# Pooling mixer, then gated three-branch attention with memory keys

A Trainium2 kernel in Tile, and a series of changes to it. Each change is traced through the code, then its result is given.

The kernel streams every weight matrix through a `Stream`: `sync` loads a piece into one of three `raw` slots (nine in the stream `mod`), most pieces are split into high and low parts, and `mm3` forms each of their products from three matmuls. Keyed pieces of `w_mod` go to `gemv` and are summed on VectorE into accumulators such as `sacc` and `gacc`. The projections use PSUM banks `m0` to `m3`, some of them `s0` to `s3`, while generators queued by `aside` advance at a fractional rate through `step`, so that pooling, normalisation and the `attend` units are emitted between projection matmuls. Each `attend` unit normalises and transposes `qk`, runs scores, probabilities and value products in stages `s0`, `s2` and `s4`, and multiplies the result into `ur`. Tile orders reads and writes and hands out slots by tag, most tags of `a3` and every PSUM tag having a single slot.

## The inputs

The reference program's inputs, by name, type and shape:

~~~text
x: float32 [1, 512, 2048]
c: float32 [1, 2048]
w_mod: float32 [1, 2048, 6144]
b_mod: float32 [1, 6144]
pool_w_in: float32 [1, 2048, 4096]
pool_w_grp: float32 [1, 4, 512, 512]
pool_scale: float32 [1, 2048]
pool_w_out: float32 [1, 2048, 2048]
gla_w_in: float32 [0, 2048, 6144]
gla_fwd_w1: float32 [0, 2048, 16]
gla_fwd_w2: float32 [0, 16, 1024]
gla_fwd_b: float32 [0, 1024]
gla_bwd_w1: float32 [0, 2048, 16]
gla_bwd_w2: float32 [0, 16, 1024]
gla_bwd_b: float32 [0, 1024]
gla_norm_g: float32 [0, 512]
gla_w_out: float32 [0, 2048, 2048]
attn_w_in: float32 [0, 2048, 5120]
attn_q_norm_g: float32 [0, 128]
attn_k_norm_g: float32 [0, 128]
attn_w_out: float32 [0, 2048, 2048]
final_norm_g: float32 [2048]
mem_2: float32 [1, 256, 2048]
norm_gain_2: float32 [1, 2048]
mem_norm_gain_2: float32 [1, 2048]
w_in_2: float32 [1, 2048, 12300]
b_forget_2: float32 [1, 12]
q_gain_a_2: float32 [1, 64]
k_gain_a_2: float32 [1, 64]
sinks_a_2: float32 [1, 12]
q_gain_b_2: float32 [1, 64]
k_gain_b_2: float32 [1, 64]
q_gain_c_2: float32 [1, 128]
k_gain_c_2: float32 [1, 128]
w_mem_kv_2: float32 [1, 2048, 1024]
w_branch_a_2: float32 [1, 768, 2048]
w_branch_b_2: float32 [1, 768, 2048]
w_branch_c_2: float32 [1, 512, 2048]
w_out_2: float32 [1, 2048, 2048]
~~~

## The kernel

This version passes the check below. Parts that the changes do not touch are left out, as marked.

~~~python
import numpy as np
from contextlib import ExitStack
import concourse.bass as bass
import concourse.tile as tile
from concourse import mybir
F32 = mybir.dt.float32
F32R = mybir.dt.float32r
AF = mybir.ActivationFunctionType
ALU = mybir.AluOpType
AX = mybir.AxisListType
PSUM = bass.MemoryType.PSUM
P = 128
D = 2048
T = 512
NT = T // P
NK = D // P
MEM = 256
EPS = 1e-6
NEG = -1e30
POOL_WINDOWS = (2, 4, 8, 16)
SLOPES = [float(v) for v in np.exp2(np.float32(-8.0) * np.arange(1, 13, dtype=np.float32) / np.float32(12))]
R_BMOD, R_C, R_PS, R_NG, R_MG, R_QA, R_KA, R_QB, R_KB, R_QC, R_KC = 0, 48, 64, 80, 96, 112, 113, 114, 115, 116, 117
NROWS = 118
QA, KA, VA, ZA, QB, KB, VB, ZB, FB, GL = 0, 768, 1024, 1280, 2048, 2816, 3584, 4352, 5120, 6156
class Stream:
    def __init__(self, nc, plan, raw, hl, bufs, ahead):
        self.nc, self.plan, self.hlp = nc, plan, hl
        self.raw, self.bufs, self.out = raw, bufs, 0
        self.ahead = ahead
        self.nd = self.ns = 0
        self.raws, self.ready, self.queue = {}, [], []
        self.gemv = None
        self.more, self.made = None, 0
    def lend(self, pool):
        self.more, self.ahead = pool, self.ahead + 2
    def give_back(self):
        self.more, self.ahead = None, self.ahead - 2
    def _dma(self):
        pool, w, row0, kc, n, segs, key = self.plan[self.nd]
        raw = self.raw.tile([P, 1024], F32, tag="raw", name="raw")
        v = raw[:, : kc * n].rearrange("p (j n) -> p j n", n=n)
        for c0, m, d0 in segs:
            src = w[row0 : row0 + kc * P, c0 : c0 + m].rearrange("(j p) n -> p j n", p=P)
            self.nc.sync.dma_start(v[:, :, d0 : d0 + m], src)
        self.raws[self.nd] = v
        self.out += 1
        self.nd += 1
    def pump(self):
        while self.nd < len(self.plan) and self.out < self.bufs:
            self._dma()
    def _piece(self):
# ... lines 52 to 64 left out
        if key is None:
# ... lines 66 to 68 left out
            hi = hlp.tile([P, 512], F32R, tag="whi", name="whi")
            lo = hlp.tile([P, 512], F32R, tag="wlo", name="wlo")
# ... lines 71 to 73 left out
            self.nc.vector.tensor_tensor(out=l3, in0=v, in1=h3.bitcast(F32), op=ALU.subtract)
            self.ready.append((h3, l3))
        else:
            self.gemv(key, v)
# ... lines 78 to 81 left out
    def whole(self):
        self.pump()
        self.ns += 1
        return self.raws.pop(self.ns - 1)
    def done(self):
        self.out -= 1
        self.pump()
    def fill(self, n):
        while len(self.ready) < n and self._piece():
            pass
    def take(self, n=1):
        self.fill(n + self.ahead)
        r, self.ready = self.ready[:n], self.ready[n:]
        return r
def build(tc, nc, x, vecs, bgate, fg, sinks, bforget, w_mod, w_pin, w_grp, w_pout, mem, w_in, w_kv,
          w_ba, w_bb, w_bc, w_out, ident, tri, dmask, rel, csel, edge, out):
    es = ExitStack()
    with es:
        _build(es, tc, nc, x, vecs, bgate, fg, sinks, bforget, w_mod, w_pin, w_grp, w_pout, mem, w_in, w_kv,
               w_ba, w_bb, w_bc, w_out, ident, tri, dmask, rel, csel, edge, out)
def _build(es, tc, nc, x, vecs, bgate, fg, sinks, bforget, w_mod, w_pin, w_grp, w_pout, mem, w_in, w_kv,
           w_ba, w_bb, w_bc, w_out, ident, tri, dmask, rel, csel, edge, out):
    V, S, PE = nc.vector, nc.scalar, nc.tensor
    mult, add, sub, vmax, vmin = ALU.mult, ALU.add, ALU.subtract, ALU.max, ALU.min
    def r32(ap):
        return ap.bitcast(F32)
    plan = []
    def ent(w, kp, segs, n=512, kc=2, pool="S", key=None, row0=None):
        plan.append((pool, w, kp * kc * P if row0 is None else row0, kc, n, segs, key))
    for kp in range(8):
        for c in range(2):
            ent(w_kv, kp, [(512 * c, 512, 0)])
    shifts = [(k, c) for k in range(NK) for c in range(2)]
    def plan_shift(n):
        for k, c in shifts[:n]:
            ent(w_mod, 0, [(1024 * c, 1024, 0)], n=1024, kc=1, row0=k * P, key=("s", c, k))
        del shifts[:n]
    for kp in range(8):
        ent(w_pin, kp, [(0, 512, 0)])
        ent(w_pin, kp, [(512, 384, 0)], n=384)
        plan_shift((0, 0, 1, 1, 2, 2, 2, 2)[kp])
    for r in range(2):
        ent(w_pin, 0, [(896, 128, 0)], n=128, kc=8, row0=1024 * r)
        plan_shift(1)
    GRP = {2: {2: (0, 0), 5: (0, 1)}, 3: {2: (1, 0), 5: (1, 1)}, 4: {3: (2, 0), 6: (2, 1)}, 5: {3: (3, 0), 6: (3, 1)}}
    def plan_group(w, segs, n=512, grp={}, gate=None, shift=None):
        for kp in range(8):
            if gate is not None:
                ent(w_mod, kp, [(4096 + 512 * gate, 512, 0)], key=("g", gate, kp))
            ent(w, kp, segs, n=n)
            plan_shift(shift[kp] if shift else 0)
            if kp in grp:
                ent(w_grp, 0, [(0, 512, 0)], row0=512 * grp[kp][0] + 256 * grp[kp][1])
    for g in range(2, 8):
        plan_group(w_pin, [(512 * g, 512, 0)], grp=GRP.get(g, {}), shift={2: (2, 1, 1, 1, 2, 1, 1, 1), 3: (2, 1, 2, 1, 2, 1, 1, 0)}.get(g))
    for cg in range(4):
        plan_group(w_pout, [(512 * cg, 512, 0)], gate=cg)
    CG = [(5120, 346), (5466, 346), (5812, 344)]
    for c0, n in CG:
        plan_group(w_in, [(c0, n, 0)], n=n)
    for a in range(2):
        plan_group(w_in, [(QA + 384 * a, 384, 0), (KA + 128 * a, 128, 384)])
        plan_group(w_in, [(VA + 128 * a, 128, 0), (ZA + 384 * a, 384, 128)])
    for b in range(3):
        plan_group(w_in, [(QB + 256 * b, 256, 0), (KB + 256 * b, 256, 256)])
        plan_group(w_in, [(VB + 256 * b, 256, 0), (ZB + 256 * b, 256, 256)])
    BR = [(w_ba, 0, 3), (w_bb, 6, 3), (w_bc, 12, 2)]
    def plan_branch(cg, i):
        w, _, npair = BR[i]
        for kp in range(npair):
            ent(w, kp, [(512 * cg, 512, 0)])
    for cg in range(4):
        for i in range(3):
            plan_group(w_in, [(GL + 2048 * i + 512 * cg, 512, 0)])
        for i in range(3):
            plan_branch(cg, i)
    for cg in range(4):
        plan_group(w_out, [(512 * cg, 512, 0)])
    mod_plan = [("G", w_mod, j2 * 256, 2, 512, [(2048 + 512 * q, 512, 0)], ("h", q, j2)) for q in range(4) for j2 in range(8)]
    base = es.enter_context(tc.tile_pool(name="base", bufs=1))
    rawp = es.enter_context(tc.tile_pool(name="rawp", bufs=3))
    hlp = es.enter_context(tc.tile_pool(name="hlp", bufs=4))
    psp = es.enter_context(tc.tile_pool(name="psp", bufs=1, space=PSUM))
    drp = es.enter_context(tc.tile_pool(name="drp", bufs=1, space=bass.MemoryType.DRAM))
    xg_d = drp.tile([T, D], F32, name="xg_d")
    idf = base.tile([P, P], F32, name="idf")
    cols = base.tile([P, NROWS], F32, name="cols")
    gains = base.tile([P, 4], F32, name="gains")
    ones = base.tile([P, P], F32, name="ones")
    csil = base.tile([P, NK], F32, name="csil")
    r12 = base.tile([P, NT], F32, name="r12")
    r1 = base.tile([P, NT], F32, name="r1")
    st2 = base.tile([P, 2, 4, NT], F32, name="st2")
    def bank(tag, name=None):
        return psp.tile([P, 512], F32, tag=tag, name=name or tag)
# ... lines 177 to 179 left out
    def advance(lane=0):
        side = lanes[lane]
        while side:
            try:
                next(side[0][0])
                return
            except StopIteration:
                side.pop(0)
    def step():
        for lane, side in enumerate(lanes):
            if side:
                credit[lane] += side[0][1]
                while side and credit[lane] >= 1:
                    credit[lane] -= 1
                    advance(lane)
    def drain(lane=0):
        while lanes[lane]:
            advance(lane)
    def aside(gen, rate=1.0, lane=0):
        lanes[lane].append((gen, rate))
    def mm(ps, lhsT, rhs, start=False, stop=False):
        PE.matmul(ps, lhsT=lhsT, rhs=rhs, start=start, stop=stop)
    def mm3(ps, sh, sl, mh, ml, start, stop):
        mm(ps, sh, mh, start=start)
        mm(ps, sh, ml)
        mm(ps, sl, mh, stop=stop)
# ... lines 206 to 226 left out
    def chan_tile(banks, k0, ah, al, first, last, evac=None):
        def one(ps, b, k, wh, wl, start, stop):
            c = slice(b * P, (b + 1) * P)
            mm3(ps, wh[:, c], wl[:, c], ah[k], al[k], start, stop)
        tile_steps(banks, k0, one, first, last, evac)
    def tok_tile(banks, k0, ah, al, first, last, n=512, evac=None):
        def one(ps, b, k, wh, wl, start, stop):
            c = slice(b * P, (b + 1) * P)
            mm3(ps[:, :n], ah[k][:, c], al[k][:, c], wh[:, :n], wl[:, :n], start, stop)
        tile_steps(banks, k0, one, first, last, evac)
    def rsqrt(pool, y, ss, inv, n):
        a = pool.tile([P, n], F32, tag="rs_a", name="rs_a", bufs=2)
        t = pool.tile([P, n], F32, tag="rs_t", name="rs_t", bufs=2)
        V.tensor_scalar(out=a, in0=ss, scalar1=inv, scalar2=EPS, op0=mult, op1=add)
        S.activation(t, a, AF.Sqrt)
        V.reciprocal(y, t)
        V.tensor_tensor(out=t, in0=y, in1=y, op=mult)
        V.tensor_tensor(out=t, in0=t, in1=a, op=mult)
        V.tensor_scalar(out=t, in0=t, scalar1=-0.5, scalar2=1.5, op0=mult, op1=add)
        V.tensor_tensor(out=y, in0=y, in1=t, op=mult)
    M4 = ["m0", "m1", "m2", "m3"]
    S4 = ["s0", "s1", "s2", "s3"]
    kvp = ExitStack()
    kvpool = kvp.enter_context(tc.tile_pool(name="kvp", bufs=1))
    mkv = kvpool.tile([P, 2, 1024], F32, name="mkv")
    yhs = ExitStack()
    yhp = yhs.enter_context(tc.tile_pool(name="yhp", bufs=1))
    xq = [yhp.tile([P, 4, T], F32, tag=f"yh{q}", name=f"xq{q}") for q in range(4)]
    xnT = [xq[k // 4][:, k % 4, :] for k in range(NK)]
    st.lend(yhs.enter_context(tc.tile_pool(name="hlx", bufs=2)))
    sacc = [yhp.tile([P, 1024], F32, tag=f"sacc{c}", name=f"sacc{c}") for c in range(2)]
    def shift_part(c, k, v):
        w, v = csil[:, k : k + 1], v[:, 0, :]
        if k == 0:
            V.tensor_scalar(out=sacc[c], in0=v, scalar1=w, scalar2=None, op0=mult)
        else:
            V.scalar_tensor_tensor(out=sacc[c], in0=v, scalar=w, in1=sacc[c], op0=mult, op1=add)
    p0 = ExitStack()
    a0 = p0.enter_context(tc.tile_pool(name="a0", bufs=1))
    mod = Stream(nc, mod_plan, p0.enter_context(tc.tile_pool(name="gp", bufs=9)), None, 9, 0)
    rows = a0.tile([P, P], F32, name="rows")
    def nat(w, i, q, tag):
        t = base.tile([P, T], F32, tag=tag, name="nat")
        nc.sync.dma_start(t, w[i * P : (i + 1) * P, q * T : (q + 1) * T])
        return t
    nc.sync.dma_start(rows[:NROWS, :], vecs)
    nc.sync.dma_start(idf, ident)
    mems = [[nat(mem, i, 0, f"h_h{4 * i}")] for i in range(2)]
    st.pump()
    for q in range(1, 4):
        for i in range(2):
            mems[i].append(nat(mem, i, q, f"h_h{4 * i + q}"))
    V.memset(ones, 1.0)
    b = bank("s3")
    PE.transpose(b[:, :NROWS], rows[:NROWS, :], idf[:NROWS, :NROWS])
    V.tensor_copy(cols, b[:, :NROWS])
    nb = [0]
    def next_bank():
        nb[0] += 1
        return bank(S4[nb[0] % 3])
    memt = []
    def mem_pair(cp):
        b = next_bank()
        m = a0.tile([P, 2, MEM], F32, tag="memt", name="memt", bufs=4)
        for c in range(2):
            k = 2 * cp + c
            for i in range(2):
                PE.transpose(b[:, c * MEM + i * P : c * MEM + (i + 1) * P], mems[i][k // 4][:, (k % 4) * P : (k % 4 + 1) * P], idf)
        for c in range(2):
            k = 2 * cp + c
            S.activation(m[:, c, :], b[:, c * MEM : (c + 1) * MEM], AF.Copy, scale=cols[:, R_MG + k : R_MG + k + 1])
            memt.append(m[:, c, :])
    mem_pair(0)
    S.activation(csil, cols[:, R_C : R_C + NK], AF.Silu)
    bsc1 = a0.tile([P, NK], F32, name="bsc1")
    V.tensor_scalar(out=bsc1, in0=cols[:, R_BMOD + 16 : R_BMOD + 32], scalar1=1.0, scalar2=None, op0=add)
    for i, (r, d) in enumerate(((R_QA, 64), (R_QB, 64), (R_QC, 128))):
        V.tensor_scalar(out=gains[:, i : i + 1], in0=cols[:, r : r + 1], scalar1=float(np.float32(d) ** np.float32(-0.5)),
                        scalar2=None, op0=mult)
    mem_pair(1)
    ssq = a0.tile([P, 6, 4], F32, name="ssq")
    ssx = a0.tile([P, 6], F32, name="ssx")
    rx = a0.tile([P, 6], F32, name="rx")
    xts = [[] for _ in range(NT)]
    def squares(ts, i):
        for q, t in enumerate(ts):
            junk = a0.tile([P, T], F32, tag="junk", name="junk")
            S.activation(junk, t, AF.Square, accum_out=ssq[:, i, q : q + 1])
            if q % 2:
                yield
# ... lines 317 to 333 left out
    def mem_scales():
        for i in range(2):
            yield from squares(mems[i], 4 + i)
        V.tensor_reduce(out=ssx[:, 4:6], in_=ssq[:, 4:6, :], axis=AX.X, op=add)
        rsqrt(a0, rx[:, 4:6], ssx[:, 4:6], 1.0 / D, 2)
# ... lines 339 to 342 left out
    def gemv(key, v):
# ... lines 344 to 347 left out
        if j2 == 0:
            accs[g] = [a0.tile([P, 512], F32, tag=f"acc{e}", name="acc", bufs=2) for e in range(2)]
# ... lines 350 to 356 left out
    def col_sums(g):
        for q in range(4):
            for e in range(2):
                mm(colb[:, 4 * g + q : 4 * g + q + 1], accs[g][e][:, q * P : (q + 1) * P], ones[:, 0:1], start=e == 0, stop=e == 1)
    def make_xs(k):
        scl = a0.tile([P, 1], F32, tag="scl", name="scl", bufs=4)
        V.tensor_tensor(out=scl, in0=colb[:, k : k + 1], in1=bsc1[:, k : k + 1], op=add)
        S.activation(xnT[k], xnT[k], AF.Copy, scale=scl)
        S.copy(h_h[k], xnT[k])
# ... lines 366 to 387 left out
    def ev_mem(c):
        def ev(i, ps):
            V.tensor_scalar(out=mkv[:, i, c * 512 : (c + 1) * 512], in0=ps, scalar1=rx[:, 4 + i : 5 + i], scalar2=None, op0=mult)
        return ev
    def pace(rate):
        lanes[1][0] = (lanes[1][0][0], rate)
    for kp in range(8):
        if kp < 6:
            mem_pair(kp + 2)
        for c in range(2):
# ... lines 398 to 408 left out
            if i == 12:
                drain()
                pace(0.8)
                h_h.extend(base.tile([P, T], F32R, tag=f"h_h{k}", name=f"h_h{k}") for k in range(NK))
                h_l.extend(base.tile([P, T], F32R, tag=f"h_l{k}", name=f"h_l{k}") for k in range(NK))
# ... lines 414 to 434 left out
    yp = ys.enter_context(tc.tile_pool(name="yp", bufs=1))
    yr = [yp.tile([P, T], F32, tag=f"yl{k}", name=f"yr{k}") for k in range(NK)]
    y_h, y_l = [None] * NK, [None] * NK
    p1 = ExitStack()
    a1 = p1.enter_context(tc.tile_pool(name="a1", bufs=1))
    ups = [a1.tile([P, 4, 528], F32, name=f"up{i}") for i in range(2)]
    edg = a1.tile([P, 4, 2, 8], F32, name="edg")
# ... lines 442 to 445 left out
    def evac_u(g):
        def ev(b, ps):
            S.copy(ups[g % 2][:, b, 8:520], ps)
        return ev
    def pooled(i, cp, ph, pl):
# ... lines 451 to 453 left out
        while span < w:
            n = T + w - 2 * span
            t = a1.tile([P, 2, 528], F32, tag=f"tr{span % 3}", name="tr", bufs=1)
# ... lines 457 to 466 left out
        praw = a1.tile([P, 2, T], F32, tag="praw", name="praw")
# ... lines 468 to 474 left out
    def new_pool(i, cp):
        ph = a1.tile([P, 2, T], F32R, tag="ph", name="ph")
        pl = a1.tile([P, 2, T], F32R, tag="pl", name="pl")
        aside(pooled(i, cp, ph, pl), 0.5)
        return [ph[:, c, :] for c in range(2)], [pl[:, c, :] for c in range(2)]
    def grp_tile(i, cp, pool):
        drain()
        if cp == 0:
            grp_banks[i] = [bank(t) for t in S4]
        chan_tile(grp_banks[i], 0, pool[0], pool[1], cp == 0, cp == 1)
    def grp_out(i):
        for ct in range(4):
            k = 4 * i + ct
            S.activation(yr[k], grp_banks[i][ct], AF.Copy, scale=cols[:, R_PS + k : R_PS + k + 1])
            yield
    def evac_g(g):
        yh = yhp.tile([P, 4, T], F32R, tag=f"yh{g}", name=f"y_h{g}")
        sgs = []
        def ev(b, ps):
            if b % 2 == 0:
                two = yhp.tile([P, 2, T], F32, tag=f"sacc{b // 2}", name="sg")
                sgs.extend((two[:, 0, :], two[:, 1, :]))
            S.activation(sgs[b], ps, AF.Silu)
            if b == 3:
                aside(y_out(), 0.3)
        def y_out():
            for b in range(5):
# ... lines 502 to 505 left out
                if b:
                    y_l[k - 1] = yp.tile([P, T], F32R, tag=f"yl{k - 1}", name=f"y_l{k - 1}")
# ... lines 508 to 513 left out
    pool = [None]
    def pool_loop(evac, grp={}, before=None):
        banks = [bank(t) for t in M4]
        for kp in range(8):
# ... lines 518 to 527 left out
    shf = a1.tile([P, NK], F32, name="shf")
    shifted = [0]
    def add_shift():
        for k in range(NK + 1):
            if k < NK:
                S.activation(xnT[k], xnT[k], AF.Identity, bias=shf[:, k : k + 1])
                S.copy(h_h[k], xnT[k])
            if k:
                V.tensor_tensor(out=h_l[k - 1], in0=xnT[k - 1], in1=r32(h_h[k - 1]), op=sub)
                shifted[0] += 1
            yield
    gacc = {}
    def gate_part(cg, kp, v):
        if kp == 0:
            gacc[cg] = yp.tile([P, 512], F32, tag="gacc", name="gacc", bufs=2)
        for j in range(2):
            k = 2 * kp + j
            if k == 0:
                V.tensor_scalar(out=gacc[cg], in0=v[:, j, :], scalar1=csil[:, k : k + 1], scalar2=None, op0=mult)
            else:
                V.scalar_tensor_tensor(out=gacc[cg], in0=v[:, j, :], scalar=csil[:, k : k + 1], in1=gacc[cg], op0=mult, op1=add)
# ... lines 549 to 557 left out
    def begin_shift(kp):
        if kp < 7:
            return
        drain()
        sb = bank("s3", "shb")
        for k in range(NK):
            mm(sb[:, k : k + 1], sacc[k // 8][:, (k % 8) * P : (k % 8 + 1) * P], ones[:, 0:1], start=True, stop=True)
        V.tensor_tensor(out=shf, in0=sb[:, 0:NK], in1=cols[:, R_BMOD : R_BMOD + NK], op=add)
        aside(add_shift(), 0.5, 1)
    pool_loop(evac_u(2), grp=GRP[2])
    def after_shift(kp):
        while shifted[0] <= 2 * kp + 1:
            advance(1)
# ... lines 571 to 580 left out
    a2 = p2.enter_context(tc.tile_pool(name="a2", bufs=1))
    fgr = a2.tile([P, D], F32, name="fgr")
    nc.sync.dma_start(fgr, fg.partition_broadcast(P))
    bgr = a2.tile([P, D], F32, name="bgr")
    nc.sync.dma_start(bgr, bgate.partition_broadcast(P))
    def new_x(cg, ts, xrs, xgs):
        for tt in range(NT + 1):
            if tt < NT:
                V.tensor_tensor(out=xrs[tt], in0=ts[tt], in1=xrs[tt], op=add)
                xgs.append(a2.tile([P, 512], F32, tag=f"xg{tt}", name="xg"))
                V.tensor_tensor(out=xgs[tt], in0=xrs[tt], in1=fgr[:, cg * 512 : (cg + 1) * 512], op=mult)
            if tt:
                S.activation(ts[tt - 1], xrs[tt - 1], AF.Square, accum_out=st2[:, 0, cg, tt - 1 : tt])
                S.activation(ts[tt - 1], xgs[tt - 1], AF.Square, accum_out=st2[:, 1, cg, tt - 1 : tt])
            yield
# ... lines 596 to 609 left out
    def row_scales():
        ssum = a2.tile([P, 2, NT], F32, name="ssum")
        for q in range(2):
            V.tensor_tensor(out=ssum[:, q, :], in0=st2[:, q, 0, :], in1=st2[:, q, 1, :], op=add)
            for cg in (2, 3):
                V.tensor_tensor(out=ssum[:, q, :], in0=ssum[:, q, :], in1=st2[:, q, cg, :], op=add)
        rsqrt(a2, r1, ssum[:, 0, :], 1.0 / D, NT)
        V.tensor_tensor(out=ssum[:, 1, :], in0=ssum[:, 1, :], in1=r1, op=mult)
        V.tensor_tensor(out=ssum[:, 1, :], in0=ssum[:, 1, :], in1=r1, op=mult)
        rsqrt(a2, r12, ssum[:, 1, :], 1.0 / D, NT)
        V.tensor_tensor(out=r12, in0=r12, in1=r1, op=mult)
        yield
    for cg in range(4):
# ... lines 623 to 625 left out
        grow = a2.tile([P, 512], F32, tag="grow", name="grow", bufs=2)
        ts = []
        def ev(tt, ps, cg=cg, grow=grow, ts=ts, xrs=xrs, xgs=xgs):
            t = a2.tile([P, 512], F32, tag=f"t{tt}", name="t")
            V.tensor_tensor(out=t, in0=ps, in1=grow, op=mult)
            ts.append(t)
            if tt == NT - 1:
                aside(new_x(cg, ts, xrs, xgs), 0.3)
        for kp in range(0 if cg else 6, 8):
            if cg == 3 and kp == 4:
                st.give_back()
            if kp == 6:
                drain()
                for tt in range(NT):
                    if tt % 2 == 0:
                        two = yhp.tile([P, 2, T], F32, tag=f"sacc{tt // 2}", name="xr")
# ... lines 642 to 660 left out
    uraw_p = us.enter_context(tc.tile_pool(name="uraw", bufs=1))
    ur = [uraw_p.tile([P, T], F32, tag=f"ur{k}", name=f"ur{k}") for k in range(NK)]
    p3 = ExitStack()
    a3 = p3.enter_context(tc.tile_pool(name="a3", bufs=1))
    idr = a3.tile([P, P], F32R, name="idr")
    S.copy(idr, idf)
    dmf = a3.tile([P, P], F32, name="dmf")
    nc.sync.dma_start(dmf, dmask)
    dmr = a3.tile([P, P], F32R, name="dmr")
    S.copy(dmr, dmf)
    rels = a3.tile([P, 256], F32, name="rels")
    nc.sync.dma_start(rels, rel)
    csl = a3.tile([P, 12], F32, name="csl")
    nc.sync.dma_start(csl, csel)
    snk = a3.tile([P, 12], F32, name="snk")
    nc.sync.dma_start(snk, sinks.partition_broadcast(P))
    bfg = a3.tile([P, 12], F32, name="bfg")
    nc.sync.dma_start(bfg, bforget.partition_broadcast(P))
    def new_qk():
        return a3.tile([P, NT, 524], F32, tag="qk", name="qk")
    def new_vz():
        return a3.tile([P, NT, 512], F32, tag="vz", name="vz")
    def scaled(i, dst, src, tt):
        if i % 2:
            S.activation(dst, src, AF.Copy, scale=r12[:, tt : tt + 1])
        else:
            V.tensor_scalar(out=dst, in0=src, scalar1=r12[:, tt : tt + 1], scalar2=None, op0=mult)
    def head_norm(t, c0, nh, d, k0=None, kdup=None, beside=()):
        w = nh * d
        nt = t.shape[1]
        ss = a3.tile([P, nt, nh], F32, tag="hss", name="hss", bufs=2)
        rr = a3.tile([P, nt, nh], F32, tag="hrr", name="hrr", bufs=2)
        for tt in range(nt):
            sq = a3.tile([P, 512], F32, tag="sq", name="sq")
            S.activation(sq[:, :w], t[:, tt, c0 : c0 + w], AF.Square)
            V.tensor_reduce(out=ss[:, tt, :], in_=sq[:, :w].rearrange("p (h d) -> p h d", d=d), axis=AX.X, op=add)
            next(beside, None) if beside else None
            yield
# ... lines 699 to 701 left out
        for tt in range(nt):
            nq = nh if kdup is None else k0
            v = t[:, tt, c0 : c0 + nq * d].rearrange("p (h d) -> p h d", d=d)
            V.tensor_tensor(out=v, in0=v, in1=rr[:, tt, :nq].unsqueeze(2).to_broadcast([P, nq, d]), op=mult)
            if kdup is not None:
                nk = nh - k0
                kv = t[:, tt, c0 + nq * d : c0 + w].rearrange("p (h d) -> p h d", d=d)
                for e in range(2):
                    V.tensor_tensor(out=kdup[tt][:, :, e, :], in0=kv, in1=rr[:, tt, k0:].unsqueeze(2).to_broadcast([P, nk, d]), op=mult)
            yield
    nside = [0]
    def transp_split(srcs, hi, lo, gain):
        b = bank(S4[2 + nside[0] % 2])
        nside[0] += 1
        for i, s in enumerate(srcs):
            PE.transpose(b[:, i * P : (i + 1) * P], s, idf)
        n = len(srcs) * P
        S.activation(hi, b[:, :n], AF.Copy, scale=gain)
        V.scalar_tensor_tensor(out=lo, in0=b[:, :n], scalar=gain, in1=r32(hi), op0=mult, op1=sub)
    def transp_stack(srcs, outs, gain, keys):
        b = bank(S4[2 + nside[0] % 2])
        nside[0] += 1
        for i, s in enumerate(srcs):
            PE.transpose(b[:, i * P : (i + 1) * P], s, idf)
        fresh = not both
        if fresh:
            both[:] = [a3.tile([P, 1280], F32R, tag=t, name=t) for t in ("pth", "ptl")]
        c = slice(0, T) if fresh else slice(T, 2 * T)
        hi, lo = both[0][:, c], both[1][:, c]
        S.activation(hi, b, AF.Copy, scale=gain)
        V.scalar_tensor_tensor(out=lo, in0=b, scalar=gain, in1=r32(hi), op0=mult, op1=sub)
        if not fresh:
            both.clear()
        for e in range(2):
            r, o = slice(64 * e, 64 * e + 64), slice(64 - 64 * e, 128 - 64 * e)
            if keys:
                for w in (r, o):
                    nc.gpsimd.dma_start(outs[e][0][w, :], hi[r, :])
                    nc.gpsimd.dma_start(outs[e][1][w, :], lo[r, :])
            else:
                nc.gpsimd.dma_start(outs[e][0][r, :], hi[r, :])
                nc.gpsimd.dma_start(outs[e][0][o, :], lo[r, :])
        yield
    both = []
    qk12 = a3.tile([P, 12, T], F32R, name="qk12")
    qkh, qkl = qk12[:, 0:6, :], qk12[:, 6:12, :]
    vhl = a3.tile([P, 2048], F32R, name="vhl")
    mov = a3.tile([P, T], F32R, name="mov")
    ct2 = a3.tile([P, T], F32R, name="ct2")
    def forget(qk):
        lf = a3.tile([P, 512], F32, tag="pt", name="lf", bufs=2).rearrange("p (t h) -> p t h", t=NT)
        trs = a3.tile([P, T], F32, tag="sq", name="trs")
        nc.sync.dma_start(trs, tri)
        V.memset(lf, 0.0)
        xl = a3.tile([P, NT, 12], F32, name="xl")
        el = a3.tile([P, NT, 12], F32, name="el")
        V.tensor_tensor(out=xl, in0=qk[:, :, 0:12], in1=bfg.unsqueeze(1).to_broadcast([P, NT, 12]), op=add)
        S.activation(el, xl, AF.Abs)
        S.activation(el, el, AF.Exp, scale=-1.0)
        wl = a3.tile([P, NT, 12], F32, name="wl")
        fl = a3.tile([P, NT, 12], F32, name="fl")
        V.tensor_scalar(out=wl, in0=el, scalar1=1.0, scalar2=None, op0=add)
        V.scalar_tensor_tensor(out=fl, in0=wl, scalar=-1.0, in1=el, op0=add, op1=sub)
        S.activation(el, wl, AF.Ln)
        yield
        yield
        V.reciprocal(wl, wl)
        V.tensor_tensor(out=fl, in0=fl, in1=wl, op=mult)
        V.tensor_tensor(out=el, in0=el, in1=fl, op=sub)
        V.scalar_tensor_tensor(out=lf[:, :, 0:12], in0=xl, scalar=0.0, in1=el, op0=vmin, op1=sub)
        for q in (32, 64, 96):
            V.tensor_copy(lf[:, :, q : q + 12], lf[:, :, 0:12])
# ... lines 774 to 779 left out
        yield
        V.memset(r32(mov), 1.0)
        V.memset(r32(ct2), 1.0)
        S.copy(mov[0:64, :], b[0:64, :])
        V.tensor_tensor(out=mov[32:64, :], in0=b[32:64, :], in1=r32(mov[32:64, :]), op=sub)
        S.copy(ct2[64:128, :], b[64:128, :])
        V.tensor_tensor(out=ct2[96:128, :], in0=b[96:128, :], in1=r32(ct2[96:128, :]), op=sub)
        yield
    def split_v(srcs, dst, d):
        for i, s in enumerate(srcs):
            dv = dst[i]
            S.copy(dv[:, :, :d], s)
            V.tensor_tensor(out=dv[:, :, d:], in0=s, in1=r32(dv[:, :, :d]), op=sub)
            yield
    def attend(kind, unit, qk, vz):
        d = 128 if kind == "C" else 64
        nh = {"A": 6, "B": 4, "C": 4}[kind]
        h0 = unit * nh
        def silu_z():
            z = vz[:, :, zoff : zoff + nh * d]
            S.activation(z, z, AF.Silu)
            t = a3.tile([P, 1], F32, tag="tab", name="tab", bufs=2)
            S.activation(t, ones[:, 0:1], AF.Exp)
        hs = {}
        def head_state(h):
            if h not in hs:
                s = {}
                s["nm"] = a3.tile([P, NT], F32, tag="nm", name="nm", bufs=3)
                s["den"] = a3.tile([P, NT], F32, tag="den", name="den", bufs=3)
                if kind == "B" and "cs" not in s:
                    s["cs"] = a3.tile([P, T], F32R, tag="cst", name="cst", bufs=2)
                    S.activation(s["cs"], r32(ct2), AF.Copy, scale=csl[:, h0 + h : h0 + h + 1])
                hs[h] = s
            return hs[h]
        head_state(0)
        both.clear()
        if kind == "C":
            vv = vhl.rearrange("p (m h e) -> p m h e", m=2, h=4)
            zoff = 0
            silu_z()
            yield from head_norm(qk, 12, 4, 128, beside=split_v([mkv[:, m, 512:].rearrange("p (h e) -> p h e", e=128) for m in range(2)], [vv[:, m] for m in range(2)], 128))
            for h in range(4):
                transp_split([qk[:, tt, 12 + h * P : 12 + (h + 1) * P] for tt in range(NT)], qkh[:, h, :], qkl[:, h, :], gains[:, 2:3])
                yield
        elif kind == "A":
# ... lines 825 to 829 left out
            for h in range(3):
                outs = [(qk12[:, 2 * h + e, :],) * 2 for e in range(2)]
                yield from transp_stack([qk[:, tt, h * P : (h + 1) * P] for tt in range(NT)], outs, gains[:, 0:1], False)
            for j in range(2):
                transp_split([kd[tt][:, j].rearrange("p a b -> p (a b)") for tt in range(NT)], qk12[:, 6 + 2 * j, :], qk12[:, 7 + 2 * j, :],
                             cols[:, R_KA : R_KA + 1])
                yield
        else:
# ... lines 838 to 841 left out
            for h in range(4):
                hd = [2 * (h % 2) + e for e in range(2)]
                outs = [(qk12[:, 4 + i, :], qk12[:, 8 + i, :]) if h > 1 else (qk12[:, i, :],) * 2 for i in hd]
                g = gains[:, 1:2] if h < 2 else cols[:, R_KB : R_KB + 1]
                yield from transp_stack([qk[:, tt, h * P : (h + 1) * P] for tt in range(NT)], outs, g, h > 1)
        z = vz[:, :, zoff : zoff + nh * d]
        parts = {"A": [[(0, 0, 128), (1, 128, 256)], [(2, 0, 256), (3, 256, 256)]],
                 "B": [[(0, 0, 128), (1, 128, 256)], [(2, 0, 384)], [(3, 0, 512)]],
                 "C": [[(0, 0, 256), (1, 256, 256)], [(2, 0, 256), (3, 256, 256)]]}[kind]
        items = [(h, segs) for h in range(nh) for segs in parts]
        its = {}
        def release(h):
            s = hs[h]
            if kind == "C":
                os_[0] = a3.tile([P, T], F32, tag="os", name="os")
                S.copy(os_[0], s["o"])
                return
            if h % 2 == 0:
                os_[0] = a3.tile([P, T], F32, tag="os", name="os")
            here, there = slice(64 * (h % 2), 64 * (h % 2) + 64), slice(64 - 64 * (h % 2), 128 - 64 * (h % 2))
            S.copy(os_[0][here, :], s["o"][there, :])
            V.tensor_tensor(out=os_[0][here, :], in0=s["o"][here, :], in1=os_[0][here, :], op=add)
        def finish(h):
            s = hs.pop(h)
            if kind == "A":
                se = a3.tile([P, NT], F32, tag="se", name="se", bufs=2)
# ... lines 868 to 870 left out
            if kind == "C" or h % 2 == 0:
                un_[0] = a3.tile([P, NT, P], F32, tag="un", name="un")
# ... lines 873 to 878 left out
        def s0(e):
# ... lines 880 to 900 left out
            pt = a3.tile([P, 512], F32, tag="pt", name="pt", bufs=2)
# ... lines 902 to 924 left out
        def s2(e):
# ... lines 926 to 929 left out
            if segs[0][0] == 0:
                s["ph"] = a3.tile([P, 1280], F32R, tag="pth", name="pth")
                s["pl"] = a3.tile([P, 1280], F32R, tag="ptl", name="ptl")
# ... lines 933 to 943 left out
            while runs:
                x, to, m = runs.pop(0)
                reg = 1
                step_ = runs[0][1] - to if runs else 0
                while runs and runs[0][2] == m and runs[0][1] == to + reg * step_ and kind == "C":
                    runs.pop(0)
                    reg += 1
                todo.append((x, to, m, reg, step_))
            for x, to, m, reg, st_ in todo:
                src = b[:, x * P : (x + m * reg) * P]
                for i, t in enumerate((s["ph"], s["pl"])):
# ... lines 955 to 962 left out
                    else:
                        V.tensor_tensor(out=dst, in0=sv, in1=r32(hv), op=sub)
        def s4(e):
            h, segs = items[e]
            if segs[-1][0] != NT - 1:
                return
            s = hs[h]
            o = s["o"] = bank("s3")
            order = (0, 2, 1, 3) if kind == "A" else range(nk)
            for x, k in enumerate(order):
# ... lines 973 to 978 left out
                else:
                    v = vv[:, k, h // 3 if kind == "A" else h, :]
                    mm(ob, v, ph, start=st_)
                    mm(ob, v, pl, stop=sp_)
            later.append(h)
        un_, os_ = [None], [None]
        pend, later = [], []
        def flush(e, force=False):
            for q in pend:
                q[2] += 1
            if pend and (force or pend[0][2] > 0):
                un, chunk, _, os = pend.pop(0)
                b = bank(S4[(e + 1) % 2])
                for tt in range(NT):
                    PE.transpose(b[:, tt * P : (tt + 1) * P], un[:, tt, :], idf)
                V.tensor_tensor(out=ur[chunk], in0=b, in1=os, op=mult)
        ne = len(items)
        for e in range(ne + 2):
            for h in later:
                release(h)
            if e < ne:
                s0(e)
            flush(e)
            while later:
                finish(later.pop(0))
            yield
            if e >= 2:
                s4(e - 2)
            if 1 <= e <= ne:
                s2(e - 1)
            yield
        for h in later:
            release(h)
            finish(h)
        yield
        yield
        while pend:
            flush(0, True)
            yield
    kch = qkh[:, 4:6, :].rearrange("p a (b t) -> p (a b) t", t=MEM)
    kcl = qkl[:, 4:6, :].rearrange("p a (b t) -> p (a b) t", t=MEM)
    def mem_keys():
        yield from head_norm(mkv, 0, 4, 128)
        for h in range(4):
            transp_split([mkv[:, m, h * P : (h + 1) * P] for m in range(2)], kch[:, h, :], kcl[:, h, :], cols[:, R_KC : R_KC + 1])
            yield
    qk, vz = new_qk(), new_vz()
    def ev0(tt, ps):
        scaled(tt, qk[:, tt, 0:346], ps[:, :346], tt)
    def ev1(tt, ps):
        scaled(tt, qk[:, tt, 346:524], ps[:, :178], tt)
        scaled(tt + 1, vz[:, tt, 0:168], ps[:, 178:346], tt)
    def ev2(tt, ps):
        scaled(tt, vz[:, tt, 168:512], ps[:, :344], tt)
    rrow = mkv[:, 0, :T]
    def r_row():
        dg = a3.tile([P, 512], F32, tag="pt", name="dg", bufs=2)
        for tt in range(NT):
            V.tensor_scalar(out=dg[:, tt * P : (tt + 1) * P], in0=idf, scalar1=r12[:, tt : tt + 1], scalar2=None, op0=mult)
        yield
        yield
        b = bank("s1")
        mm(b, ones, dg, start=True, stop=True)
        S.copy(rrow, b)
        yield
    def proj(dst, last):
        banks = [bank(t) for t in M4]
        def ev(tt, ps):
            scaled(tt, dst[:, tt, 0:512], ps, tt)
        for kp in range(8):
            if last and kp == 7:
                drain()
            tok_tile(banks, 2 * kp, h_h, h_l, kp == 0, kp == 7, evac=ev)
    aside(mem_keys(), 0.2)
    for kp in (6, 7):
        tok_tile(cb, 2 * kp, h_h, h_l, False, kp == 7, n=n0, evac=ev0)
    aside(forget(qk), 0.3)
    aside(r_row(), 0.35)
    for (c0, n), ev in zip(CG[1:], (ev1, ev2)):
        cb = [bank(t) for t in M4]
        for kp in range(8):
            tok_tile(cb, 2 * kp, h_h, h_l, kp == 0, kp == 7, n=n, evac=ev)
    drain()
    aside(attend("C", 0, qk, vz), 0.34)
    for kind, unit in (("A", 0), ("A", 1), ("B", 0), ("B", 1), ("B", 2)):
        qk2 = new_qk()
        proj(qk2, False)
        vz2 = new_vz()
        proj(vz2, True)
        aside(attend(kind, unit, qk2, vz2), 0.41)
    p4 = ExitStack()
    u_h, u_l = [], []
    def split_u():
        for k in list(range(12, 16)) + list(range(12)):
            S.copy(u_h[k], ur[k])
            V.tensor_tensor(out=u_l[k], in0=ur[k], in1=r32(u_h[k]), op=sub)
            yield
    gt = {}
    yt = {}
    nbk = [0]
    def set_banks():
        nbk[0] += 1
        return [bank(t) for t in (S4 if nbk[0] > 2 and nbk[0] % 2 else M4)]
    def new_g(i, ct):
        if i == 1:
            return a4.tile([P, T], F32, tag=f"g{ct}", name="g")
        return uraw_p.tile([P, T], F32, tag=f"gx{ct}" if i == 0 else f"ur{12 + ct}", name="g")
    def logits(cg, i):
        nonlocal a4
        banks = set_banks()
        def ev(ct, ps):
            g = new_g(i, ct)
            gt[i, ct] = g
            V.tensor_tensor(out=g, in0=ps, in1=rrow, op=mult)
            S.activation(g, g, AF.Sigmoid)
        for kp in range(8):
            if cg == 0 and i == 1 and kp == 7:
                drain()
                p3.close()
                a4 = p4.enter_context(tc.tile_pool(name="a4", bufs=1))
                u_h.extend(a4.tile([P, T], F32R, name=f"u_h{k}") for k in range(NK))
                u_l.extend(a4.tile([P, T], F32R, name=f"u_l{k}") for k in range(NK))
                aside(split_u(), 0.4)
            chan_tile(banks, 2 * kp, h_h, h_l, kp == 0, kp == 7, evac=ev)
    def branch(cg, i):
        banks = set_banks()
        _, k0, npair = BR[i]
        def ev(ct, ps):
            g = gt[i, ct]
            if i == 0:
                y = g if cg == 3 else uraw_p.tile([P, T], F32, tag=f"ur{4 * cg + ct}", name="yraw")
                V.tensor_tensor(out=y, in0=ps, in1=g, op=mult)
                yt[4 * cg + ct] = y
            else:
                y = yt[4 * cg + ct]
                V.tensor_tensor(out=g, in0=ps, in1=g, op=mult)
                V.tensor_tensor(out=y, in0=y, in1=g, op=add)
        for kp in range(npair):
            chan_tile(banks, k0 + 2 * kp, u_h, u_l, kp == 0, kp == npair - 1, evac=ev)
    def split_ys(ks):
        for k in ks:
            S.copy(h_h[k], yt[k])
            V.tensor_tensor(out=h_l[k], in0=yt[k], in1=r32(h_h[k]), op=sub)
            yield
    a4 = None
    for cg in range(4):
# ... lines 1125 to 1128 left out
        if cg == 3:
            aside(split_ys(range(12)), 0.3)
        for i in range(3):
            branch(cg, i)
    drain()
    aside(split_ys(range(12, 16)), 0.3)
    for cg in range(4):
        banks = set_banks()
        xs = []
        for tt in range(NT):
            xv = new_g(cg % 2, tt)
            nc.sync.dma_start(xv, xg_d[tt * P : (tt + 1) * P, cg * 512 : (cg + 1) * 512])
            xs.append(xv)
        def ev(tt, ps, cg=cg, xs=xs):
            n = 512 if (cg, tt) != (3, NT - 1) else 256
            for c in range(0, 512, n):
                xv, o = xs[tt][:, c : c + n], cg * 512 + c
                V.scalar_tensor_tensor(out=xv, in0=xv, scalar=r1[:, tt : tt + 1], in1=ps[:, c : c + n], op0=mult, op1=add)
                nc.sync.dma_start(out[tt * P : (tt + 1) * P, o : o + n], xv)
        for kp in range(8):
            if kp == 6:
                drain()
            tok_tile(banks, 2 * kp, h_h, h_l, kp == 0, kp == 7, evac=ev)
    p4.close()
    us.close()
    kvp.close()
def host_arrays(inputs):
    f = lambda n: np.ascontiguousarray(np.asarray(inputs[n]))
    v = lambda n: f(n).reshape(-1)
    two = lambda n: np.concatenate([v(n), v(n)])
    vecs = np.concatenate([v("b_mod"), v("c"), v("pool_scale"), v("norm_gain_2"), v("mem_norm_gain_2"),
                           two("q_gain_a_2"), two("k_gain_a_2"), two("q_gain_b_2"), two("k_gain_b_2"),
                           v("q_gain_c_2"), v("k_gain_c_2")]).reshape(NROWS, P)
    i = np.arange(P)
    tri = np.concatenate([(i[:, None] <= i[None, :]).astype(np.float32), np.ones((P, T - P), np.float32)], 1)
# ... lines 1164 to 1177 left out
    return {
        "x": f("x").reshape(T, D), "vecs": vecs, "bgate": v("b_mod")[2 * D :], "fg": v("final_norm_g"),
        "sinks": v("sinks_a_2"), "bforget": v("b_forget_2"), "w_mod": f("w_mod")[0], "w_pin": f("pool_w_in")[0],
        "w_grp": f("pool_w_grp").reshape(4 * 512, 512), "w_pout": f("pool_w_out")[0], "mem": f("mem_2")[0],
        "w_in": f("w_in_2")[0], "w_kv": f("w_mem_kv_2")[0], "w_ba": f("w_branch_a_2")[0], "w_bb": f("w_branch_b_2")[0],
# ... lines 1183 to 1186 left out
def kernel(**inputs):
    import concourse.bacc as bacc
    from concourse.bass_utils import run_bass_kernel_spmd
    nc = bacc.Bacc("TRN2", target_bir_lowering=False, num_devices=1, dynamic_dma_scratch_size=1024)
    arrays = {k: np.ascontiguousarray(a) for k, a in host_arrays(inputs).items()}
    aps = {k: nc.dram_tensor(k, a.shape, mybir.dt.from_np(a.dtype), kind="ExternalInput").ap() for k, a in arrays.items()}
    o = nc.dram_tensor("out_0_dram", (T, D), F32, kind="ExternalOutput").ap()
    with tile.TileContext(nc) as tc:
        with tc.manual_schedule():
            build(tc, nc, out=o, **aps)
    r = run_bass_kernel_spmd(nc, [arrays], core_ids=[0])
    return r.results[0]["out_0_dram"].reshape(1, T, D)
~~~

## The check

Each version is built for the chip and then run in the instruction-level simulator with its race detector on. The run must end, and the outputs must be finite and agree with the reference within bounds. A version can fail by a data race (a PSUM bank conflict among them), a semaphore race, a deadlock, NaN or inf, wrong values, a read of memory that it has not written, or a refusal by the build. The simulator fills memory that was never written with NaN and refuses most reads of bytes that still belong to an earlier tile. Tile gives a tile its slot at its first write; tiles of one tag take their slots in the order in which the code first writes them, while other ready work may be reordered; a deadlock over slots is found when the kernel is built.

## Change 1, to the kernel above

~~~diff
--- before.py
+++ after.py
@@ -723,14 +723,18 @@
         nside[0] += 1
         for i, s in enumerate(srcs):
             PE.transpose(b[:, i * P : (i + 1) * P], s, idf)
-        fresh = not both
-        if fresh:
+        if len(both) != 2:
             both[:] = [a3.tile([P, 1280], F32R, tag=t, name=t) for t in ("pth", "ptl")]
-        c = slice(0, T) if fresh else slice(T, 2 * T)
+            c = slice(0, 512)
+            both.append(None)
+        else:
+            c = slice(512, 1024)
         hi, lo = both[0][:, c], both[1][:, c]
         S.activation(hi, b, AF.Copy, scale=gain)
         V.scalar_tensor_tensor(out=lo, in0=b, scalar=gain, in1=r32(hi), op0=mult, op1=sub)
-        if not fresh:
+        if both[-1] is None:
+            both.pop()
+        if c.start:
             both.clear()
         for e in range(2):
             r, o = slice(64 * e, 64 * e + 64), slice(64 - 64 * e, 128 - 64 * e)
@@ -812,7 +816,6 @@
                 hs[h] = s
             return hs[h]
         head_state(0)
-        both.clear()
         if kind == "C":
             vv = vhl.rearrange("p (m h e) -> p m h e", m=2, h=4)
             zoff = 0
@@ -986,7 +989,7 @@
         def flush(e, force=False):
             for q in pend:
                 q[2] += 1
-            if pend and (force or pend[0][2] > 0):
+            if pend and (force or pend[0][2] > 1):
                 un, chunk, _, os = pend.pop(0)
                 b = bank(S4[(e + 1) % 2])
                 for tt in range(NT):
~~~

The change rewrites how `transp_stack` tracks the two halves of its `pth`/`ptl` pair, drops `both.clear()` at the start of `attend`, and raises the age threshold in `flush` from 0 to 1. Two things are to be checked: whether every tile that `both` carries into a new `attend` still holds its slot, and whether `flush` reads each pending `un` and `os` before their successors are written.

`transp_stack` runs three times in unit `("A", 0)`. The first call makes a `pth`/`ptl` pair, the second takes columns 512 to 1024 and clears, and the third leaves a new pair in `both`. Without `both.clear()`, unit `("A", 1)` writes that old pair, although `s2` of unit 0 needs the same single slots in between. That is a fault, but kind C is traced earlier and calls only `transp_split`.

Kind C has 8 items, so `s4` queues heads 0 to 3 at `e` = 3, 5, 7 and 9. Head 2 is released and finished at `e` = 8; `flush(9)` raises its age to 1, and `> 1` keeps it pending. After the loop, `release(h)` for head 3 issues `S.copy(os_[0], s["o"])`. The one `os` slot is head 2's until the multiply in `flush(0, True)`, two yields later.

Under `tc.manual_schedule()` ScalarE and VectorE issue their instructions in the order written. The weight splits emitted in those yields stay unfinished behind the copy, all three `raw` slots stay held, and the multiply queued after them never frees `os`.

Verdict: it deadlocks.

Result: the version deadlocked.

~~~text
DeadlockException: Deadlock detected!
Tile raw_7039 (needed by I-7040, InstDMACopy from kernel.py::44) is waiting for a slot of tag 'raw' (without tag= or offset=, a tile's tag is its name) of pool 'rawp' (bufs=3); all of that tag's slots are held by raw_6870, raw_6923, raw_6992.
Tile os_7030 (needed by I-7031, InstTensorCopy from kernel.py::860) is waiting for a slot of tag 'os' (without tag= or offset=, a tile's tag is its name) of pool 'a3' (bufs=1); all of that tag's slots are held by os_6954.
If the tiles on a line above must be live at the same time, raise bufs= for their tag or give some of them another tag.
  line 1197, in kernel: with tile.TileContext(nc) as tc:
~~~

## Change 2, to the kernel above

~~~diff
--- before.py
+++ after.py
@@ -269,9 +269,9 @@
         t = base.tile([P, T], F32, tag=tag, name="nat")
         nc.sync.dma_start(t, w[i * P : (i + 1) * P, q * T : (q + 1) * T])
         return t
-    nc.sync.dma_start(rows[:NROWS, :], vecs)
     nc.sync.dma_start(idf, ident)
     mems = [[nat(mem, i, 0, f"h_h{4 * i}")] for i in range(2)]
+    nc.sync.dma_start(rows[:NROWS, :], vecs)
     st.pump()
     for q in range(1, 4):
         for i in range(2):
@@ -723,26 +723,16 @@
         nside[0] += 1
         for i, s in enumerate(srcs):
             PE.transpose(b[:, i * P : (i + 1) * P], s, idf)
-        fresh = not both
-        if fresh:
-            both[:] = [a3.tile([P, 1280], F32R, tag=t, name=t) for t in ("pth", "ptl")]
-        c = slice(0, T) if fresh else slice(T, 2 * T)
-        hi, lo = both[0][:, c], both[1][:, c]
-        S.activation(hi, b, AF.Copy, scale=gain)
-        V.scalar_tensor_tensor(out=lo, in0=b, scalar=gain, in1=r32(hi), op0=mult, op1=sub)
-        if not fresh:
-            both.clear()
         for e in range(2):
             r, o = slice(64 * e, 64 * e + 64), slice(64 - 64 * e, 128 - 64 * e)
+            hi = outs[e][0]
+            S.activation(hi[r, :], b[r, :], AF.Copy, scale=gain[r, :])
             if keys:
-                for w in (r, o):
-                    nc.gpsimd.dma_start(outs[e][0][w, :], hi[r, :])
-                    nc.gpsimd.dma_start(outs[e][1][w, :], lo[r, :])
-            else:
-                nc.gpsimd.dma_start(outs[e][0][r, :], hi[r, :])
-                nc.gpsimd.dma_start(outs[e][0][o, :], lo[r, :])
-        yield
-    both = []
+                S.activation(hi[o, :], b[r, :], AF.Copy, scale=gain[r, :])
+            for w in ((r, o) if keys else (o,)):
+                V.scalar_tensor_tensor(out=outs[e][1][w, :], in0=b[r, :], scalar=gain[r, :], in1=r32(hi[r, :]), op0=mult, op1=sub)
+            if e or keys:
+                yield
     qk12 = a3.tile([P, 12, T], F32R, name="qk12")
     qkh, qkl = qk12[:, 0:6, :], qk12[:, 6:12, :]
     vhl = a3.tile([P, 2048], F32R, name="vhl")
@@ -812,7 +802,6 @@
                 hs[h] = s
             return hs[h]
         head_state(0)
-        both.clear()
         if kind == "C":
             vv = vhl.rearrange("p (m h e) -> p m h e", m=2, h=4)
             zoff = 0
@@ -986,7 +975,7 @@
         def flush(e, force=False):
             for q in pend:
                 q[2] += 1
-            if pend and (force or pend[0][2] > 0):
+            if pend and (force or pend[0][2] > 1):
                 un, chunk, _, os = pend.pop(0)
                 b = bank(S4[(e + 1) % 2])
                 for tt in range(NT):
@@ -1140,11 +1129,8 @@
             nc.sync.dma_start(xv, xg_d[tt * P : (tt + 1) * P, cg * 512 : (cg + 1) * 512])
             xs.append(xv)
         def ev(tt, ps, cg=cg, xs=xs):
-            n = 512 if (cg, tt) != (3, NT - 1) else 256
-            for c in range(0, 512, n):
-                xv, o = xs[tt][:, c : c + n], cg * 512 + c
-                V.scalar_tensor_tensor(out=xv, in0=xv, scalar=r1[:, tt : tt + 1], in1=ps[:, c : c + n], op0=mult, op1=add)
-                nc.sync.dma_start(out[tt * P : (tt + 1) * P, o : o + n], xv)
+            V.scalar_tensor_tensor(out=xs[tt], in0=xs[tt], scalar=r1[:, tt : tt + 1], in1=ps, op0=mult, op1=add)
+            nc.sync.dma_start(out[tt * P : (tt + 1) * P, cg * 512 : (cg + 1) * 512], xs[tt])
         for kp in range(8):
             if kp == 6:
                 drain()
~~~

The change has `transp_stack` write `outs` directly from PSUM, raises the threshold in `flush` to 1, loads `rows` after `idf` and the first two `mems` tiles, and stores the last output tile whole. Two things are to be checked: whether `flush` reads each pending `un` and `os` before a later head writes those tags, and whether the activations and subtractions fill both halves of every `outs` tile with matching rows.

In kind C every head takes its own `os`, and the tag has one slot. `s4` acts on items 1, 3, 5 and 7, so head 2 is released and finished at `e` = 8, and head 3 enters `later` at `e` = 9. `flush(9)` counts head 2's entry to 1, and `pend[0][2] > 1` is false. The tail then emits `release(h)` and `finish(h)` for head 3, two yields, and only afterwards `flush(0, True)`, whose multiply reads head 2's `os`.

So `S.copy(os_[0], s["o"])` waits for a slot whose last reader is emitted after it. Under `tc.manual_schedule()` ScalarE issues its instructions in the order written, and it stops there. Weight splits emitted in the two yields remain unfinished behind it: the three `raw` slots stay held, the next load waits, and VectorE reaches the split's subtraction into `l3` before the multiply. The circle is closed.

The halves are right. A query tile gets high parts in rows `r` and low parts in `o`; a key's `outs[e][0]` gets high parts in both, and `outs[e][1]` low parts in both.

Verdict: it deadlocks.

Result: the version deadlocked.

~~~text
DeadlockException: Deadlock detected!
Tile raw_7039 (needed by I-7040, InstDMACopy from kernel.py::44) is waiting for a slot of tag 'raw' (without tag= or offset=, a tile's tag is its name) of pool 'rawp' (bufs=3); all of that tag's slots are held by raw_6870, raw_6923, raw_6992.
Tile os_7030 (needed by I-7031, InstTensorCopy from kernel.py::846) is waiting for a slot of tag 'os' (without tag= or offset=, a tile's tag is its name) of pool 'a3' (bufs=1); all of that tag's slots are held by os_6954.
If the tiles on a line above must be live at the same time, raise bufs= for their tag or give some of them another tag.
  line 1180, in kernel: with tile.TileContext(nc) as tc:
~~~

## Change 3, to the kernel above

~~~diff
--- before.py
+++ after.py
@@ -1065,7 +1065,7 @@
         proj(qk2, False)
         vz2 = new_vz()
         proj(vz2, True)
-        aside(attend(kind, unit, qk2, vz2), 0.41)
+        aside(attend(kind, unit, qk2, vz2), 0.4)
     p4 = ExitStack()
     u_h, u_l = [], []
     def split_u():
@@ -1140,11 +1140,8 @@
             nc.sync.dma_start(xv, xg_d[tt * P : (tt + 1) * P, cg * 512 : (cg + 1) * 512])
             xs.append(xv)
         def ev(tt, ps, cg=cg, xs=xs):
-            n = 512 if (cg, tt) != (3, NT - 1) else 256
-            for c in range(0, 512, n):
-                xv, o = xs[tt][:, c : c + n], cg * 512 + c
-                V.scalar_tensor_tensor(out=xv, in0=xv, scalar=r1[:, tt : tt + 1], in1=ps[:, c : c + n], op0=mult, op1=add)
-                nc.sync.dma_start(out[tt * P : (tt + 1) * P, o : o + n], xv)
+            V.scalar_tensor_tensor(out=xs[tt], in0=xs[tt], scalar=r1[:, tt : tt + 1], in1=ps, op0=mult, op1=add)
+            nc.sync.dma_start(out[tt * P : (tt + 1) * P, cg * 512 : (cg + 1) * 512], xs[tt])
         for kp in range(8):
             if kp == 6:
                 drain()
~~~

The change lowers the rate of the five later `attend` generators from 0.41 to 0.4 and writes the last output tile with one operation and one store. Two things are to be checked: whether each `attend` has issued all its reads of `qk` before the next `proj` evacuates into that tag, and whether the single `scalar_tensor_tensor` and store cover the same columns of `out` as the halves.

Tag `qk` has one slot, and `proj(qk2, False)` evacuates into it in the last of eight `tok_tile` calls. Kind C, still at 0.34, meets the same window. Before its last transposes of `qk` it passes eight yields in the two printed loops of `head_norm` and three in its loop over `transp_split`. After normalisation, A has two `transp_stack` yields before its last transposes of `qk`, and B has three, so in the printed lines neither needs more than C. At 0.4 the same steps give more advances than at 0.34, so those reads are emitted before the evacuation. The rest of each generator but the last is emptied by `drain()` at `kp == 7` of the next `proj(vz2, True)`, before `vz2` is evacuated.

Only the tile `(cg, tt)` = (3, 3) was cut, into columns 0 to 255 and 256 to 511; every other tile already used `n = 512`. The single operation covers all 512 columns of `xs[tt]` and `ps` with the same `r1` column. The store addresses `cg * 512` to `(cg + 1) * 512`, the union of the halves, and reads the tile that the operation wrote.

Verdict: it passes the check.

Result: the version passed the check.

## Change 4, to the kernel above

~~~diff
--- before.py
+++ after.py
@@ -723,15 +723,12 @@
         nside[0] += 1
         for i, s in enumerate(srcs):
             PE.transpose(b[:, i * P : (i + 1) * P], s, idf)
-        fresh = not both
-        if fresh:
+        if nside[0] % 2 or not both:
             both[:] = [a3.tile([P, 1280], F32R, tag=t, name=t) for t in ("pth", "ptl")]
-        c = slice(0, T) if fresh else slice(T, 2 * T)
+        c = slice(512 * (nside[0] % 2 == 0), 512 * (nside[0] % 2 == 0) + 512)
         hi, lo = both[0][:, c], both[1][:, c]
         S.activation(hi, b, AF.Copy, scale=gain)
         V.scalar_tensor_tensor(out=lo, in0=b, scalar=gain, in1=r32(hi), op0=mult, op1=sub)
-        if not fresh:
-            both.clear()
         for e in range(2):
             r, o = slice(64 * e, 64 * e + 64), slice(64 - 64 * e, 128 - 64 * e)
             if keys:
@@ -812,7 +809,6 @@
                 hs[h] = s
             return hs[h]
         head_state(0)
-        both.clear()
         if kind == "C":
             vv = vhl.rearrange("p (m h e) -> p m h e", m=2, h=4)
             zoff = 0
~~~

The change makes `transp_stack` choose a fresh `pth`/`ptl` pair and its half by the parity of `nside[0]`, and removes every `both.clear()`. Two things are to be checked: whether the tiles in `both` still hold their slots whenever an even `nside[0]` reuses them, and whether the increments in `transp_split` leave each unit's `transp_stack` calls on halves that no pending read needs.

`nside[0]` counts `transp_split` and `transp_stack` calls alike. `mem_keys` and kind C make four splits each, so unit `("A", 0)` starts at 8. Its stack calls reach 9, 10 and 11: 9 makes a pair, 10 takes that pair's columns 512 to 1024, and 11 makes a second pair, which stays in `both`. Two splits lead to 13. The first stack call of unit `("A", 1)` reaches 14, which is even with `both` filled, so it writes the upper half of unit 0's pair.

Those columns are unused, so no pending read is overwritten, but the slot decides. `pth` and `ptl` have one slot each, and the old pair keeps them until unit 1's call. In between, `s2` of unit 0 must write new `pth` and `ptl` tiles, and its copy out of `b` waits.

Unit 1's `S.activation(hi, b, AF.Copy, scale=gain)` needs `bank(S4[2 + nside[0] % 2])` with 13, tag `s3`. Unit 0's `o` banks come first in that single slot, and their matmuls read `ph` and `pl`, which wait for `pth`. Neither side can move.

Verdict: it deadlocks.

Result: the version deadlocked.

~~~text
DeadlockException: Deadlock detected!
Tile raw_7508 (needed by I-7509, InstDMACopy from kernel.py::44) is waiting for a slot of tag 'raw' (without tag= or offset=, a tile's tag is its name) of pool 'rawp' (bufs=3); all of that tag's slots are held by raw_7315, raw_7377, raw_7454.
Tile pth_7497 (needed by I-7502, InstTensorCopy from kernel.py::958) is waiting for a slot of tag 'pth' (without tag= or offset=, a tile's tag is its name) of pool 'a3' (bufs=1); all of that tag's slots are held by pth_7388.
Tile s2_7545 (needed by I-7546, InstMatmult from kernel.py::933) is waiting for a slot of tag 's2' (without tag= or offset=, a tile's tag is its name) of pool 'psp' (bufs=1); all of that tag's slots are held by s2_7496.
If the tiles on a line above must be live at the same time, raise bufs= for their tag or give some of them another tag.
[cut]
~~~

## Change 5, to the kernel above

~~~diff
--- before.py
+++ after.py
@@ -723,26 +723,16 @@
         nside[0] += 1
         for i, s in enumerate(srcs):
             PE.transpose(b[:, i * P : (i + 1) * P], s, idf)
-        fresh = not both
-        if fresh:
-            both[:] = [a3.tile([P, 1280], F32R, tag=t, name=t) for t in ("pth", "ptl")]
-        c = slice(0, T) if fresh else slice(T, 2 * T)
-        hi, lo = both[0][:, c], both[1][:, c]
-        S.activation(hi, b, AF.Copy, scale=gain)
-        V.scalar_tensor_tensor(out=lo, in0=b, scalar=gain, in1=r32(hi), op0=mult, op1=sub)
-        if not fresh:
-            both.clear()
         for e in range(2):
             r, o = slice(64 * e, 64 * e + 64), slice(64 - 64 * e, 128 - 64 * e)
+            hi = outs[e][0]
+            S.activation(hi[r, :], b[r, :], AF.Copy, scale=gain[r, :])
             if keys:
-                for w in (r, o):
-                    nc.gpsimd.dma_start(outs[e][0][w, :], hi[r, :])
-                    nc.gpsimd.dma_start(outs[e][1][w, :], lo[r, :])
-            else:
-                nc.gpsimd.dma_start(outs[e][0][r, :], hi[r, :])
-                nc.gpsimd.dma_start(outs[e][0][o, :], lo[r, :])
-        yield
-    both = []
+                S.activation(hi[o, :], b[r, :], AF.Copy, scale=gain[r, :])
+            for w in ((r, o) if keys else (o,)):
+                V.scalar_tensor_tensor(out=outs[e][1][w, :], in0=b[r, :], scalar=gain[r, :], in1=r32(hi[r, :]), op0=mult, op1=sub)
+            if e or keys:
+                yield
     qk12 = a3.tile([P, 12, T], F32R, name="qk12")
     qkh, qkl = qk12[:, 0:6, :], qk12[:, 6:12, :]
     vhl = a3.tile([P, 2048], F32R, name="vhl")
@@ -812,7 +802,6 @@
                 hs[h] = s
             return hs[h]
         head_state(0)
-        both.clear()
         if kind == "C":
             vv = vhl.rearrange("p (m h e) -> p m h e", m=2, h=4)
             zoff = 0
~~~

The change removes the staging tiles and gpsimd DMAs from `transp_stack`, which now writes `outs` from PSUM with ScalarE and VectorE and yields twice for keys. Two things are to be checked: whether the writes across `r` and `o` put the right high and low parts in both halves of each `outs` tile, and whether `attend` still finishes reading `qk` before the next `proj` overwrites it.

For queries, both members of `outs[e]` are one tile. ScalarE writes the scaled `b[r, :]` to its rows `r`, and VectorE writes the remainder to rows `o`, the layout that the two DMAs made. For keys, ScalarE fills `r` and `o` of `outs[e][0]` from the same `b[r, :]`, and VectorE fills both halves of `outs[e][1]`. Every remainder subtracts `hi[r, :]`, rounded from the same rows. Crossing halves is what `S.copy(os_[0][here, :], s["o"][there, :])` already does on ScalarE; on VectorE the SBUF inputs `hi[r, :]` and `gain[r, :]` start at the same partition, as the Trainium skill, "VectorE: DVE Perf Modes", asks. The Trainium skill, "PSUM — Partial Sum Buffer", allows VectorE one PSUM tensor input, and `b` is the only one.

Queries still yield once per call. In B, the calls with `h` = 2 and 3 are keys and yield twice, but the transposes that read `qk` precede the `for e` loop. Before the last of them stand 1 + 1 + 2 = 4 yields instead of 3. Kind C fits the eight yields in the two printed loops of `head_norm` and three more into the same `proj(qk2, False)` at 0.34. In the printed lines B needs one more at 0.41, a rate a fifth higher, so its reads still precede the evacuation. The staging pair and `both` have no user left to order.

Verdict: it passes the check.

Result: the version passed the check.

## Change 6, to the kernel above

~~~diff
--- before.py
+++ after.py
@@ -111,20 +111,19 @@
     for kp in range(8):
         for c in range(2):
             ent(w_kv, kp, [(512 * c, 512, 0)])
+    for kp in range(8):
+        ent(w_pin, kp, [(0, 512, 0)])
+        ent(w_pin, kp, [(512, 384, 0)], n=384)
     shifts = [(k, c) for k in range(NK) for c in range(2)]
     def plan_shift(n):
         for k, c in shifts[:n]:
             ent(w_mod, 0, [(1024 * c, 1024, 0)], n=1024, kc=1, row0=k * P, key=("s", c, k))
         del shifts[:n]
-    for kp in range(8):
-        ent(w_pin, kp, [(0, 512, 0)])
-        ent(w_pin, kp, [(512, 384, 0)], n=384)
-        plan_shift((0, 0, 1, 1, 2, 2, 2, 2)[kp])
     for r in range(2):
         ent(w_pin, 0, [(896, 128, 0)], n=128, kc=8, row0=1024 * r)
-        plan_shift(1)
+    plan_shift(2)
     GRP = {2: {2: (0, 0), 5: (0, 1)}, 3: {2: (1, 0), 5: (1, 1)}, 4: {3: (2, 0), 6: (2, 1)}, 5: {3: (3, 0), 6: (3, 1)}}
-    def plan_group(w, segs, n=512, grp={}, gate=None, shift=None):
+    def plan_group(w, segs, n=512, grp={}, gate=None, shift=0):
         for kp in range(8):
             if gate is not None:
                 ent(w_mod, kp, [(4096 + 512 * gate, 512, 0)], key=("g", gate, kp))
~~~

The change plans the first `w_pin` pieces without `w_mod` shift pieces between them, replaces the later single calls with one `plan_shift(2)`, and makes the default of `shift` 0. Two things are to be checked: whether all 32 entries of `shifts` are still planned before `begin_shift` reads `sacc`, and whether `take` and `whole` still meet the entries of `plan` in the order their callers expect.

`shifts` holds 16 values of `k` times 2 of `c`, 32 entries. In the version it starts from, the `w_pin` loop plans 0+0+1+1+2+2+2+2 = 10 of them, the two `r` trips plan 2, and groups 2 and 3 plan 10 each, 32 in all. After the change the loop plans none and `plan_shift(2)` plans 2. The groups keep their tuples, 2+1+1+1+2+1+1+1 and 2+1+2+1+2+1+1+0, so 22 are planned. The list runs by `k`, hence `k` = 0 to 10 are loaded for both `c`, and `k` = 11 to 15 never are. The default `shift=0` is as false as `None` and adds nothing.

The entries without a key keep their sequence for `take` and `whole`, keyed ones go to `self.gemv(key, v)`, and `mod_plan` is untouched.

`shift_part` adds one `csil` column times one block of `w_mod` per entry. Both `sacc` tiles therefore lack 5 of 16 blocks, 640 of 2048 rows. `begin_shift` sums them into all 16 columns of `shf`, and `add_shift` puts this incomplete bias on every `xnT[k]` and so into `h_h` and `h_l`. The output is wrong without any stall.

Verdict: it gives wrong values.

Result: the version gave wrong values.

~~~text
output 0 (1, 512, 2048): relative error 4.814e-01 (under 2e-2 is asked for); farthest at (0, 410, 304): -32.52972412109375 for 143.5229034423828
~~~
